# A change to a kernel

A Trainium2 kernel in Tile. Each change is traced through the code before it is run; then its result is given, and at the end why.

## The inputs

From the reference program:

~~~python
D_MODEL = 2048
BATCH = 1
SEQ = 256
DEPTH = 1
HEAD_DIM = 128
N_ATTN_HEADS = 8
ATTN_WIDTH = N_ATTN_HEADS * HEAD_DIM
N_CONV_GROUPS = 8
CONV_CH = N_CONV_GROUPS * HEAD_DIM
MIX_WIDTH = ATTN_WIDTH + CONV_CH
IN_COLS = 3 * ATTN_WIDTH + 2 * CONV_CH
CONV_K = 31
MOBA_BLOCK = 256
MOBA_TOPK = 3
Q_CHUNK = 128
D_FF = -(-8 * D_MODEL // (3 * 256)) * 256
N_MOD = 6
RMS_EPS = 1e-6
LN_EPS = 1e-5
NEG_INF = -1e30
CHUNK = 64
N_META = 16
D_ATTN = D_MODEL // 2
ATTN_HEADS = D_ATTN // HEAD_DIM
POOL_WINDOWS = (2, 4, 8, 16)
N_POOL_GROUPS = len(POOL_WINDOWS)
D_POOL = D_MODEL // 2
POOL_GROUP_DIM = D_POOL // N_POOL_GROUPS
D_FF_2 = 11 * D_MODEL // 4
CONV_WIDTH = 3
Q_BLOCK = 128
EPS = 1e-6
SPLIT_SIZES = (D_ATTN, D_ATTN, D_ATTN, ATTN_HEADS, D_POOL, D_MODEL, D_MODEL)
SPLIT_IDX = tuple(int(i) for i in np.cumsum(SPLIT_SIZES)[:-1])
D_IN = sum(SPLIT_SIZES)
F_OFF = 3 * D_ATTN
_drawn_inputs = setup_inputs
def setup_inputs(seed=0):
    out = dict(first_inputs(seed))
    for name, value in second_inputs(seed + 1).items():
        if name != "x":
            out[name + "_2"] = value
    return out
def setup_inputs(seed=0):
    import zlib
    import numpy as np
    out = dict(_drawn_inputs(seed))
    spreads = {}
    factors = {'mix_pre_g': 7.378,
     'mix_post_g': 7.185,
     'conv_b': 4.908,
     'conv_ln_g': 7.377,
     'conv_ln_b': 8.0,
     'ffn_pre_g': 5.957,
     'ffn_post_g': 7.903,
     'mix_pre_g_2': 3.217,
     'mix_post_g_2': 11.642,
     'ffn_pre_g_2': 9.057,
     'ffn_conv_b_2': 21.383,
     'ffn_post_g_2': 65.15}
    for name, (base, spread) in spreads.items():
        noise = np.random.default_rng([zlib.crc32(name.encode()), seed]).standard_normal(out[name].shape)
        drawn = base * np.exp(spread * noise) if base else spread * noise
        out[name] = __import__('jax').numpy.asarray(drawn.astype(out[name].dtype))
    for name, factor in factors.items():
        out[name] = (out[name] * factor).astype(out[name].dtype)
    return out
~~~

## The kernel

This version passes the check below. Parts that the changes do not touch are left out, as marked.

~~~python
from contextlib import ExitStack
import concourse.bass as bass
import concourse.tile as tile
from concourse import mybir
from concourse._compat import with_exitstack
F32 = mybir.dt.float32
FR = mybir.dt.float32r
BF = mybir.dt.bfloat16
AF = mybir.ActivationFunctionType
ALU = mybir.AluOpType
AX = mybir.AxisListType
D = 2048
KT = D // 128
S = 256
H = 8
HD = 128
CK = 31
DFF = 5632
FT = DFF // 128
NM = 16
L2 = NM + S
SCALE = HD ** -0.5
RMS_EPS = 1e-6
LN_EPS = 1e-5
NEG = -1e30
KO1 = 6
KO2 = 6
QKB = 3.6
WOB = 2.9
THIRDS = ((0, 4), (4, 8), (8, 11))
def _columns(spec):
    off, at = 0, {}
    for name, n in spec:
        at[name] = slice(off, off + n)
        off += n
    return at, off
C1, NC1 = _columns((
    ("ident", 128), ("ada_b", 96), ("mix_pre", 16), ("mix_post", 16),
))
C2, NC2 = _columns((
    ("mask", L2), ("conv_w", 8 * CK), ("conv_b", 8), ("ln_g", 8), ("ln_b", 8),
    ("ffn_pre", 16), ("ffn_post", 16),
    ("mix_pre_2", 16), ("mix_post_2", 16), ("ffn_pre_2", 16),
    ("bq", 8), ("bk", 8), ("bv", 8), ("bu", 8), ("bga", 16), ("bgp", 16), ("bf", 1),
    ("pool_scale", 8), ("conv_w_2", 3 * 88), ("conv_b_2", 88), ("meta_last", 32), ("meta_mask", NM),
))
@with_exitstack
def tile_two_blocks(ctx: ExitStack, tc: tile.TileContext, x, c, col1, col2, meta_t, ada, w_in_ko, w_in_t,
                    w_v, w_out_1, ffn_ko_1, ffn_half_1, ffn_up_1, ffn_dn_1, w_in_ko_2, w_f_2, w_in_t_2, pool_w_2,
                    w_gates_2, w_po_2, w_out_2, post_rows_2, ffn_ko_2, ffn_up_2, ffn_dn_2, out):
    nc = tc.nc
    cst = ctx.enter_context(tc.tile_pool(name="cst", bufs=1))
    slab = ctx.enter_context(tc.tile_pool(name="slab", bufs=1))
    wp = ctx.enter_context(tc.tile_pool(name="wp", bufs=4))
    tp = ctx.enter_context(tc.tile_pool(name="tp", bufs=4))
    sp = ctx.enter_context(tc.tile_pool(name="sp", bufs=4))
    ps = ctx.enter_context(tc.tile_pool(name="ps", bufs=1, space=bass.MemoryType.PSUM))
    V, A, PE = nc.vector, nc.scalar, nc.tensor
    def acc():
        return ps.tile([128, 512], F32, name="acc", tag="acc", bufs=6)
    def small_ps():
        return ps.tile([128, 512], F32, name="sps", tag="sps", bufs=2)
    def tmp():
        return tp.tile([128, 512], F32, name="tmp", tag="tmp")
    def col(n=2):
        return sp.tile([128, n], F32, name=f"col{n}", tag=f"col{n}")
    def take(tag):
        return slab.tile([128, 4352], F32, name=tag, tag=tag)
    def view(t, k, n, off=0):
        return t[:, off:off + k * n].rearrange("p (k n) -> p k n", n=n)
    def raw(src, n):
        t = wp.tile([128, 2048], F32, name="raw", tag="raw")
        nc.sync.dma_start(t[:, :n], src)
        return t
    def split(src, n):
        hi = wp.tile([128, 1024], FR, name="whi", tag="whi", bufs=3)
        lo = wp.tile([128, 1024], FR, name="wlo", tag="wlo", bufs=3)
        A.copy(hi[:, :n], src)
        V.tensor_sub(lo[:, :n], src, hi[:, :n].bitcast(F32))
        return hi, lo
    def split_act(hi, lo, src):
        A.copy(hi.bitcast(FR), src)
        V.tensor_sub(lo.bitcast(FR), src, hi)
    def mm3(o, wh, wl, xh, xl, start, stop):
        PE.matmul(o, lhsT=wh, rhs=xh, start=start, stop=False)
        PE.matmul(o, lhsT=wh, rhs=xl, start=False, stop=False)
        PE.matmul(o, lhsT=wl, rhs=xh, start=False, stop=stop)
    bgq, debt = [], [0.0]
    def later(cost, f):
        bgq.append((cost, f))
    def bg(us):
        debt[0] = min(debt[0] + us, us) if not bgq else debt[0] + us
        while bgq and debt[0] > 0:
            cost, f = bgq.pop(0)
            debt[0] -= cost
            f()
    def bg_all():
        while bgq:
            bgq.pop(0)[1]()
        debt[0] = 0.0
    def gemm_t(o, src, xh, xl, k0=0, nk=16):
        r = raw(src, nk * 128)
        for h in range(0, nk, 8):
            hi, lo = split(r[:, h * 128:(h + 8) * 128], 1024)
            for i in range(8):
                k = k0 + h + i
                s = slice(i * 128, i * 128 + 128)
                mm3(o, hi[:, s], lo[:, s], xh(k), xl(k), h + i == 0, h + i == nk - 1)
    def gemm_t32(o, src, x):
        r = raw(src, 2048)
        for k in range(KT):
            PE.matmul(o, lhsT=r[:, k * 128:k * 128 + 128], rhs=x[:, k], start=k == 0, stop=k == KT - 1)
    def gemm_n(o0, o1, src, xh, xl, ks, start, stop):
        r = raw(src, 2048)
        for h in range(2):
            hi, lo = split(r[:, h * 1024:(h + 1) * 1024], 1024)
            for i in range(2):
                k = ks[2 * h + i]
                s = slice(i * 512, i * 512 + 512)
                st = start and h + i == 0
                sp_ = stop and h == 1 and i == 1
                for t, o in ((0, o0), (1, o1)):
                    q = slice(t * 128, t * 128 + 128)
                    PE.matmul(o, lhsT=xh(k)[:, q], rhs=hi[:, s], start=st, stop=False)
                    PE.matmul(o, lhsT=xh(k)[:, q], rhs=lo[:, s], start=False, stop=False)
                    PE.matmul(o, lhsT=xl(k)[:, q], rhs=hi[:, s], start=False, stop=sp_)
    k1 = cst.tile([128, NC1], F32, name="k1")
    k2 = cst.tile([128, NC2], F32, name="k2")
    X = cst.tile([128, 2, D], F32, name="X")
    cb = cst.tile([128, D], F32, name="cb")
    ones = cst.tile([128, 128], F32, name="ones")
    mean_c = cst.tile([128, 128], F32, name="mean_c")
    mhalf = cst.tile([128, 16], F32, name="mhalf")
    junk_v = cst.tile([128, 512], BF, name="junk_v")
    junk_a = cst.tile([128, 512], BF, name="junk_a")
    hm = cst.tile([128, KT, NM], F32, name="hm")
    crow = wp.tile([128, 2048], F32, name="raw", tag="raw")
    nc.sync.dma_start(crow[0:1], c)
    nc.sync.dma_start(k1, col1)
    for t in range(2):
        for h in range(2):
            nc.sync.dma_start(X[:, t, h * 1024:(h + 1) * 1024], x[t, :, h * 1024:(h + 1) * 1024])
    V.memset(ones, 1.0)
# ... lines 144 to 146 left out
    def kc(name):
        return k1[:, C1[name]] if name in C1 else k2[:, C2[name]]
    ada_b = kc("ada_b").rearrange("p (m k) -> p m k", k=16)
    def rsqrt(o, ss, n, eps):
        m = col(16)
        w = ss.shape[1]
        V.tensor_scalar(m[:, :w], ss, 1.0 / n, eps, op0=ALU.mult, op1=ALU.add)
        nc.gpsimd.tensor_tensor(o, m[:, :w], mhalf[:, :w], op=ALU.pow)
    def diag(rs):
        d = tp.tile([128, 2, 128], F32, name="diag", tag="diag", bufs=2)
        for t in range(2):
            V.tensor_scalar(d[:, t], ident, rs[:, t:t + 1], None, op0=ALU.mult)
        return d
    def sumsq_x(ss):
        for t in range(2):
            for q in range(4):
                A.activation(junk_a, X[:, t, q * 512:(q + 1) * 512], AF.Square, accum_out=ss[:, t, q:q + 1])
    def rstd_of(ss, n=D):
        s2, rs = col(2), col(2)
        V.tensor_reduce(s2, ss, axis=AX.X, op=ALU.add)
        rsqrt(rs, s2, n, RMS_EPS)
        return rs
    def ss_tile():
        return sp.tile([128, 2, 4], F32, name="ss4", tag="ss4")
    def norm_t(d, k):
        p = small_ps()
        for t in range(2):
            PE.matmul(p[:, t * 128:t * 128 + 128], lhsT=X[:, t, k * 128:k * 128 + 128], rhs=d[:, t],
                      start=True, stop=True)
        return p[:, :256]
    def ada_acc(m, k, o):
        r = raw(ada[m, k], 2048)
        for q in range(4):
            s = slice(q * 512, q * 512 + 512)
            V.scalar_tensor_tensor(junk_v, r[:, s], 1.0, cb[:, s], op0=ALU.mult, op1=ALU.mult,
                                   accum_out=o[:, q:q + 1])
    def scale_shift(msc, msh, gname, k, s):
        a = sp.tile([128, 2, 4], F32, name="ada4", tag="ada4")
        def end():
            ada_acc(msh, k, a[:, 1])
            r = col(2)
            V.tensor_reduce(r, a, axis=AX.X, op=ALU.add)
            V.tensor_add(s[:, 1:2], r[:, 1:2], ada_b[:, msh, k:k + 1])
            V.tensor_add(r[:, 0:1], r[:, 0:1], ada_b[:, msc, k:k + 1])
            V.scalar_tensor_tensor(s[:, 0:1], r[:, 0:1], 1.0, kc(gname)[:, k:k + 1], op0=ALU.add, op1=ALU.mult)
        return (lambda: ada_acc(msc, k, a[:, 0])), end
    def scsh():
        return sp.tile([128, 2], F32, name="scsh", tag="scsh", bufs=18)
    def gain_rows(G, m, post):
        ga = sp.tile([128, KT, 4], F32, name="gacc", tag="gacc", bufs=1)
        gc = sp.tile([128, KT], F32, name="gcol", tag="gcol", bufs=1)
        def one(k):
            ada_acc(m, k, ga[:, k])
        def chunk(q):
            s = slice(4 * q, 4 * q + 4)
            V.tensor_reduce(gc[:, s], ga[:, s], axis=AX.X, op=ALU.add)
            V.tensor_add(gc[:, s], gc[:, s], ada_b[:, m, s])
            V.tensor_mul(gc[:, s], gc[:, s], kc(post)[:, s])
            rows_from(G, gc, q)
        for q in range(4):
            for k in range(4 * q, 4 * q + 4):
                later(2.5, lambda k=k: one(k))
            later(1.2, lambda q=q: chunk(q))
    def rows_from(G, gc, q):
        d4 = tmp()
        for i in range(4):
            V.tensor_scalar(d4[:, i * 128:i * 128 + 128], ident, gc[:, 4 * q + i:4 * q + i + 1], None, op0=ALU.mult)
        p = small_ps()
        PE.matmul(p, lhsT=ones, rhs=d4, start=True, stop=True)
        A.copy(G[:, q * 512:(q + 1) * 512], p)
    def residual(yg, ssy):
        rs = rstd_of(ssy)
        ssx = ss_tile()
        for t in range(2):
            for q in range(4):
                s = slice(q * 512, q * 512 + 512)
                V.scalar_tensor_tensor(X[:, t, s], yg[:, t, s], rs[:, t:t + 1], X[:, t, s],
                                       op0=ALU.mult, op1=ALU.add)
                A.activation(junk_a, X[:, t, s], AF.Square, accum_out=ssx[:, t, q:q + 1])
        return ssx
    ssx = ss_tile()
    sumsq_x(ssx)
    for q in range(4):
        p = small_ps()
        PE.matmul(p, lhsT=ones[0:1, :], rhs=crow[0:1, q * 512:(q + 1) * 512], start=True, stop=True)
        A.activation(cb[:, q * 512:(q + 1) * 512], p, AF.Silu)
    dg = diag(rstd_of(ssx))
    HA, HB = take("HA"), take("HB")
    hh, hl = view(HA, KT, 256), view(HB, KT, 256)
    Cb = take("C")
    h32 = view(Cb, KT, 256)
    Bb = take("B")
    upad = view(Bb, 8, 286)
    V.memset(upad[:, :, 0:30], 0.0)
    Ab = take("A")
    cy = view(Ab, 8, 256)
    vt = view(Ab, 2, 1024, 2048)
    def hhf(k):
        return hh[:, k].bitcast(FR)
    def hlf(k):
        return hl[:, k].bitcast(FR)
    def h_tile(k, s, dgt):
        p = norm_t(dgt, k)
        V.tensor_scalar(h32[:, k], p, s[:, 0:1], s[:, 1:2], op0=ALU.mult, op1=ALU.add)
        split_act(hh[:, k], hl[:, k], h32[:, k])
    def glu(i, p):
        sg = tmp()
        A.activation(sg[:, :256], p[:, 256:], AF.Sigmoid)
        V.tensor_mul(upad[:, i, 30:], sg[:, :256], p[:, :256])
    cw = kc("conv_w").rearrange("p (i k) -> p i k", k=CK)
    def conv_taps(i, t0, t1):
        for t in range(t0, t1):
            u = upad[:, i, t:t + 256]
            if t == 0:
                V.tensor_scalar(cy[:, i], u, cw[:, i, 0:1], kc("conv_b")[:, i:i + 1], op0=ALU.mult, op1=ALU.add)
            else:
                V.scalar_tensor_tensor(cy[:, i], u, cw[:, i, t:t + 1], cy[:, i], op0=ALU.mult, op1=ALU.add)
    def conv_queue(i):
        for t0 in range(0, CK, 8):
            later(3.1, lambda t0=t0: conv_taps(i, t0, min(CK, t0 + 8)))
    accs = [acc() for _ in range(KO1)]
    for k in range(KT):
        s = scsh()
        for f in scale_shift(1, 0, "mix_pre", k, s):
            f()
        if k == 0:
            nc.sync.dma_start(k2, col2)
        h_tile(k, s, dg)
        w = raw(w_in_ko[k], 12 * 128)
        for i in range(KO1):
            for g in range(2):
                o = (2 * i + g) * 128
                PE.matmul(accs[i][:, g * 256:g * 256 + 256], lhsT=w[:, o:o + 128], rhs=h32[:, k],
                          start=k == 0 and g == 0, stop=k == KT - 1 and g == 1)
    for i in range(KO1):
        glu(i, accs[i])
        conv_queue(i)
    for i in range(KO1, 8):
        p = acc()
        for g in range(2):
            gemm_t32(p[:, g * 256:g * 256 + 256], w_in_t[2 * (i - KO1) + g], h32)
            bg(6.0)
        glu(i, p)
        conv_queue(i)
    for n in range(2):
        o = [acc(), acc()]
        for kq in range(4):
            w = raw(w_v[n, kq], 2048)
            for i in range(4):
                k = 4 * kq + i
                for t in range(2):
                    PE.matmul(o[t], lhsT=h32[:, k, t * 128:t * 128 + 128], rhs=w[:, i * 512:i * 512 + 512],
                              start=k == 0, stop=k == KT - 1)
            bg(6.5)
        for t in range(2):
            A.copy(vt[:, t, n * 512:n * 512 + 512], o[t])
    mh, ml = {}, {}
    def mix_slabs():
        mh[0], ml[0] = view(take("C"), KT, 256), view(take("D"), KT, 256)
    def ln_mean():
        p = small_ps()
        for i in range(8):
            PE.matmul(p[:, :256], lhsT=mean_c, rhs=cy[:, i], start=i == 0, stop=i == 7)
        for i in range(8):
            V.tensor_sub(cy[:, i], cy[:, i], p[:, :256])
    def ln_rest():
        p = small_ps()
        for i in range(8):
            sq = tmp()
            A.activation(sq[:, :256], cy[:, i], AF.Square)
            for t in range(2):
                PE.matmul(p[:, t:t + 1], lhsT=sq[:, t * 128:t * 128 + 128], rhs=ones[:, 0:1],
                          start=i == 0 and t == 0, stop=i == 7 and t == 1)
        rs = col(2)
        rsqrt(rs, p[:, 0:2], 1024, LN_EPS)
        d = diag(rs)
        pb = small_ps()
        PE.matmul(pb[:, :256], lhsT=ones, rhs=d, start=True, stop=True)
        rb = tmp()
        A.copy(rb[:, :256], pb[:, :256])
        for i in range(8):
            t = tmp()
            V.tensor_mul(t[:, :256], cy[:, i], rb[:, :256])
            A.activation(t[:, 256:], t[:, :256], AF.Silu, scale=kc("ln_g")[:, i:i + 1], bias=kc("ln_b")[:, i:i + 1])
            split_act(mh[0][:, 8 + i], ml[0][:, 8 + i], t[:, 256:])
    mix_slabs()
    later(3.0, ln_mean)
    later(6.0, ln_rest)
    sc2 = [scsh() for _ in range(KT)]
    have = []
    def sc2_queue(k):
        a, b = scale_shift(4, 3, "ffn_pre", k, sc2[k])
        later(2.6, a)
        later(2.6, b)
        later(0.0, lambda: have.append(k))
    for k in range(8):
        sc2_queue(k)
    mask = kc("mask")
    m1 = mask[:, 16:272]
    def softmax(s_ap, o_ap, msk, cq=None):
        n = s_ap.shape[0]
        if cq is None:
            V.scalar_tensor_tensor(o_ap, s_ap, SCALE, msk, op0=ALU.mult, op1=ALU.add)
        else:
            V.scalar_tensor_tensor(o_ap, s_ap, cq, msk, op0=ALU.add, op1=ALU.add)
        prob(o_ap, n)
    def prob(o_ap, n):
        mx, sm = col(1), col(1)
        mx, sm = mx[:n], sm[:n]
        V.tensor_reduce(mx, o_ap, axis=AX.X, op=ALU.max, negate=True)
        A.activation(o_ap, o_ap, AF.Exp, bias=mx, accum_out=sm)
        V.reciprocal(sm, sm)
        A.activation(o_ap, o_ap, AF.Copy, scale=sm)
    def attn_head(h, qt, kt):
        p = small_ps()
        PE.matmul(p[:, 0:128], lhsT=qt[:, 0:128], rhs=kt[:, 0:128], start=True, stop=True)
        PE.matmul(p[:, 128:384], lhsT=qt[:, 128:256], rhs=kt, start=True, stop=True)
        s = tmp()
        softmax(p[:, 0:128], s[:, 0:128], m1[:, 128:256])
        softmax(p[:, 128:384], s[:, 128:384], m1)
        pt = small_ps()
        for i in range(3):
            PE.transpose(pt[:, i * 128:i * 128 + 128], s[:, i * 128:i * 128 + 128], ident)
        pts = tmp()
        A.copy(pts[:, :384], pt[:, :384])
        po = small_ps()
        hs = slice(h * 128, h * 128 + 128)
        PE.matmul(po[:, 0:256], lhsT=vt[:, 0, hs], rhs=pts[:, 0:256], start=True, stop=False)
        PE.matmul(po[:, 128:256], lhsT=vt[:, 1, hs], rhs=pts[:, 256:384], start=False, stop=True)
        split_act(mh[0][:, h], ml[0][:, h], po[:, :256])
    qk = view(Bb, 8, 256, 8 * 286)
    for h in range(H):
        p = acc()
        j = 2 * (8 - KO1) + 2 * h
        for g in range(2):
            gemm_t(p[:, g * 256:g * 256 + 256], w_in_t[j + g], hhf, hlf)
            bg(QKB)
        qt, kt = qk[:, 2 * (h % 4)], qk[:, 2 * (h % 4) + 1]
        A.copy(qt, p[:, :256])
        A.copy(kt, p[:, 256:])
        attn_head(h, qt, kt)
    while len(bgq) > 24:
        bgq.pop(0)[1]()
    left, bgq[:] = bgq[:], []
    y = view(take("A"), 2, D)
    G = take("B")
    gain_rows(G, 2, "mix_post")
    bgq += left
    ssy = ss_tile()
    def mhf(k):
        return mh[0][:, k].bitcast(FR)
    def mlf(k):
        return ml[0][:, k].bitcast(FR)
    def y_out(y, G, o, t, n, ssy):
        s = slice(n * 512, n * 512 + 512)
        A.activation(junk_a, o, AF.Square, accum_out=ssy[:, t, n:n + 1])
        V.tensor_mul(y[:, t, s], o, G[:, s])
    for n in range(4):
        o = [acc(), acc()]
        order = (0, 2, 3, 1)
        for i, kq in enumerate(order):
            gemm_n(o[0], o[1], w_out_1[n, kq], mhf, mlf, range(4 * kq, 4 * kq + 4), i == 0, i == 3)
            bg(WOB)
        for t in range(2):
            y_out(y, G, o[t], t, n, ssy)
    def down(src, ah, al, y, k0, k1, base, first, last, G, ssy, us=0.0):
        for n in range(4):
            o = [acc(), acc()]
            for kq in range(k0, k1):
                gemm_n(o[0], o[1], src[n, kq], ah, al, range(4 * kq - base, 4 * kq - base + 4), kq == k0, kq == k1 - 1)
                bg(us)
            s = slice(n * 512, n * 512 + 512)
            for t in range(2):
                if first:
                    A.copy(y[:, t, s], o[t])
                elif not last:
                    V.tensor_add(y[:, t, s], y[:, t, s], o[t])
                else:
                    V.tensor_add(y[:, t, s], y[:, t, s], o[t])
                    A.activation(junk_a, y[:, t, s], AF.Square, accum_out=ssy[:, t, n:n + 1])
                    V.tensor_mul(y[:, t, s], y[:, t, s], G[:, s])
    dg = diag(rstd_of(residual(y, ssy)))
    HA, HB = take("HA"), take("HB")
    hh, hl = view(HA, KT, 256), view(HB, KT, 256)
    def ffn_h1(k):
        while k not in have:
            bgq.pop(0)[1]()
        p = norm_t(dg, k)
        t = tmp()
        V.tensor_scalar(t[:, :256], p, sc2[k][:, 0:1], sc2[k][:, 1:2], op0=ALU.mult, op1=ALU.add)
        split_act(hh[:, k], hl[:, k], t[:, :256])
    act = {}
    def actf(w):
        return lambda k: act[w][:, k].bitcast(FR)
    def swiglu(j, p, q=None):
        t = tmp()
        if q is not None:
            u = tmp()
            V.tensor_add(u, p, q)
            p = u
        A.activation(t[:, :256], p[:, :256], AF.Silu)
        V.tensor_mul(t[:, 256:], t[:, :256], p[:, 256:])
        split_act(act["h"][:, j], act["l"][:, j], t[:, 256:])
    def ahead(prod, ks, body, n=2):
        ks = list(ks)
        for k in ks[:n]:
            prod(k)
        for i, k in enumerate(ks):
            if i + n < len(ks):
                prod(ks[i + n])
            body(k)
    for k in range(8, KT):
        sc2_queue(k)
    part = [view(take(t), 8, 512) for t in ("A", "B")]
    act["h"], act["l"] = view(take("C"), 16, 256), view(take("D"), 16, 256)
    for half in range(2):
        ks = range(8 * half, 8 * half + 8)
        accs = [acc() for _ in range(KO1)]
        def body(k):
            r = raw(ffn_ko_1[k], 12 * 128)
            for h in range(2):
                hi, lo = split(r[:, h * 768:(h + 1) * 768], 768)
                for i in range(6):
                    g = i % 2
                    mm3(accs[3 * h + i // 2][:, g * 256:g * 256 + 256], hi[:, i * 128:i * 128 + 128],
                        lo[:, i * 128:i * 128 + 128], hhf(k), hlf(k), k == ks[0] and g == 0, k == ks[-1] and g == 1)
            if half == 0:
                bg(1.0)
        ahead(ffn_h1, ks, body)
        for j in range(16):
            if j < KO1:
                p = accs[j]
            else:
                p = acc()
                r = raw(ffn_half_1[half, j - KO1], 2048)
                for g in range(2):
                    hi, lo = split(r[:, g * 1024:(g + 1) * 1024], 1024)
                    for i, k in enumerate(ks):
                        mm3(p[:, g * 256:g * 256 + 256], hi[:, i * 128:i * 128 + 128], lo[:, i * 128:i * 128 + 128],
                            hhf(k), hlf(k), i == 0, i == 7)
                if half == 0:
                    bg(2.6)
            q = part[j // 8][:, j % 8]
            if half == 0:
                A.copy(q, p)
            else:
                swiglu(j, p, q)
    y = view(take("A"), 2, D)
    G = take("B")
    gain_rows(G, 5, "ffn_post")
    def meta():
        mt = tmp()
        nc.sync.dma_start(mt[:, :256], meta_t)
        sq = tmp()
        A.activation(sq[:, :256], mt[:, :256], AF.Square)
        p = small_ps()
# ... lines 503 to 506 left out
        for k in range(KT):
            V.scalar_tensor_tensor(hm[:, k], mt[:, k * 16:k * 16 + 16], kc("mix_pre_2")[:, k:k + 1], rs,
                                   op0=ALU.mult, op1=ALU.mult)
    later(8.0, meta)
    ssy = ss_tile()
    for ti, (k0, k1_) in enumerate(THIRDS):
        if ti:
            act["h"], act["l"] = view(take("C"), 16, 256), view(take("D"), 16, 256)
            for j in range(4 * k0, 4 * k1_):
                p = acc()
                for g in range(2):
                    gemm_t(p[:, g * 256:g * 256 + 256], ffn_up_1[j - 16, g], hhf, hlf)
                    bg(2.0)
                swiglu(j - 4 * k0, p)
        down(ffn_dn_1, actf("h"), actf("l"), y, k0, k1_, 4 * k0, ti == 0, ti == 2, G, ssy, 2.0)
    bg_all()
    dg = diag(rstd_of(residual(y, ssy)))
    HA, HB = take("HA"), take("HB")
    hh, hl = view(HA, KT, L2), view(HB, KT, L2)
# ... lines 526 to 528 left out
    def norm_split(k, p, g, hk, lk):
        A.activation(hk.bitcast(FR), p, AF.Copy, scale=g)
        V.scalar_tensor_tensor(lk.bitcast(FR), p, g, hk, op0=ALU.mult, op1=ALU.subtract)
    def from14(k):
        return hh[:, k, 14:].bitcast(FR)
    def from14l(k):
        return hl[:, k, 14:].bitcast(FR)
# ... lines 536 to 543 left out
    accs = [acc() for _ in range(KO2)]
    def body(k):
        r = raw(w_in_ko_2[k], 768)
        hi, lo = split(r[:, :768], 768)
        for i in range(KO2):
            mm3(accs[i][:, :L2], hi[:, i * 128:i * 128 + 128], lo[:, i * 128:i * 128 + 128], hhf(k), hlf(k),
                k == 0, k == KT - 1)
    ahead(lambda k: norm_split(k, norm_t(dg, k), gp2[:, k:k + 1], hh[:, k, 16:], hl[:, k, 16:]), range(KT), body)
    def u_out(i, p):
        A.activation(up2[(i // 2) % 2][:, i % 2, 16:], p[:, :L2], AF.Identity, bias=kc("bu")[:, i:i + 1])
# ... lines 554 to 571 left out
    rw = raw(pool_w_2, 2048)
    def pool_mm(g, hi, lo):
        dh, dl = dsplit[g % 2]
        for n in range(2):
            p = acc()
            for k in range(2):
                o = ((g % 2) * 2 + k) * 256 + n * 128
                mm3(p[:, :258], hi[:, o:o + 128], lo[:, o:o + 128], dh[:, k].bitcast(FR), dl[:, k].bitcast(FR),
                    k == 0, k == 1)
            i = 2 * g + n
            norm_split(i, p[:, :258], kc("pool_scale")[:, i:i + 1], plh[:, i], pll[:, i])
    fb = view(take("B"), 2, 528)[0:8]
    ncT = sp.tile([8, L2], F32, name="ncT", tag="ncT", bufs=1)
    nck = sp.tile([128, 2, 8], F32, name="nck", tag="nck", bufs=1)
# ... lines 586 to 622 left out
    Bb = take("B")
    vk = view(Bb, 2, 1024)
    vm = Bb[0:16, 2048:3072]
    def v_out(h, p):
        t = tmp()
        A.activation(t[:, :L2], p[:, :L2], AF.Identity, bias=kc("bv")[:, h:h + 1])
        q = small_ps()
        for i in range(2):
            PE.transpose(q[:, i * 128:i * 128 + 128], t[:, 16 + 128 * i:144 + 128 * i], ident)
        PE.transpose(q[0:16, 256:384], t[:, 0:16], ident)
        hs = slice(h * 128, h * 128 + 128)
        A.copy(vk[:, :, hs], q[:, 0:256].rearrange("p (t d) -> p t d", d=128))
        A.copy(vm[:, hs], q[0:16, 256:384])
# ... lines 636 to 645 left out
    bqs = sp.tile([128, 8], F32, name="bqs", tag="bqs", bufs=1)
# ... lines 647 to 671 left out
        hs = slice(h * 128, h * 128 + 128)
# ... lines 673 to 676 left out
    def attn_meta():
# ... lines 678 to 680 left out
        cd = sp.tile([8, 8, 2], F32, name="cd", tag="cd", bufs=1)
# ... lines 682 to 713 left out
    def plane(t):
        return lambda k: t[:, k].bitcast(FR)
# ... lines 716 to 718 left out
        ga = tmp()
# ... lines 720 to 733 left out
    G = take("HA")
    nc.sync.dma_start(G[:, :D], bass.AP(tensor=post_rows_2.tensor, offset=post_rows_2.offset, ap=[[0, 128], [1, D]]))
    y = view(take("D"), 2, D)
    ym = sp.tile([128, KT, 2], F32, name="ym", tag="ym", bufs=1)
# ... lines 738 to 752 left out
    def col_rms(src):
        sq = sp.tile([128, 2, KT], F32, name="sq2", tag="sq2", bufs=1)
        s2 = col(2)
        V.tensor_mul(sq, src.rearrange("p k t -> p t k"), src.rearrange("p k t -> p t k"))
        V.tensor_reduce(s2, sq, axis=AX.X, op=ALU.add)
        p = small_ps()
        PE.matmul(p[:, 0:2], lhsT=ones, rhs=s2, start=True, stop=True)
        rs = col(2)
        rsqrt(rs, p[:, 0:2], D, RMS_EPS)
        return rs.rearrange("p (o t) -> p o t", o=1).to_broadcast([128, KT, 2])
    def gcol(name):
        return kc(name).rearrange("p (k o) -> p k o", o=1).to_broadcast([128, KT, 2])
# ... lines 765 to 771 left out
    dg = diag(rstd_of(residual(y, ssy)))
    HA, HB = take("HA"), take("HB")
    hh, hl = view(HA, KT, 258), view(HB, KT, 258)
    split_act(hh[:, :, 0:2], hl[:, :, 0:2], ym)
    fp2 = kc("ffn_pre_2")
    cw2 = kc("conv_w_2").rearrange("p (j k) -> p j k", k=3)
    def conv3(o, p, j):
        A.activation(o, p[:, 0:256], AF.Identity, scale=cw2[:, j, 0:1], bias=kc("conv_b_2")[:, j:j + 1])
        V.scalar_tensor_tensor(o, p[:, 1:257], cw2[:, j, 1:2], o, op0=ALU.mult, op1=ALU.add)
        V.scalar_tensor_tensor(o, p[:, 2:258], cw2[:, j, 2:3], o, op0=ALU.mult, op1=ALU.add)
    def geglu(j, slot, pg, pv):
        t = tmp()
        conv3(t[:, :256], pg, j)
        A.activation(t[:, :256], t[:, :256], AF.Gelu_apprx_tanh)
        conv3(t[:, 256:], pv, FT + j)
        V.tensor_mul(t[:, 256:], t[:, 256:], t[:, :256])
        split_act(act["h"][:, slot], act["l"][:, slot], t[:, 256:])
    accs = [acc() for _ in range(KO2)]
    def body(k):
        r = raw(ffn_ko_2[k], 768)
        hi, lo = split(r[:, :768], 768)
        for i in range(KO2):
            mm3(accs[i][:, :258], hi[:, i * 128:i * 128 + 128], lo[:, i * 128:i * 128 + 128], hhf(k), hlf(k),
                k == 0, k == KT - 1)
    ahead(lambda k: norm_split(k, norm_t(dg, k), fp2[:, k:k + 1], hh[:, k, 2:], hl[:, k, 2:]), range(KT), body)
    y = view(take("C"), 2, D)
    G = take("D")
    nc.sync.dma_start(G[:, :D], bass.AP(tensor=post_rows_2.tensor, offset=post_rows_2.offset + D, ap=[[0, 128], [1, D]]))
    ssy = ss_tile()
    for ti, (k0, k1_) in enumerate(THIRDS):
        act["h"], act["l"] = view(take("A"), 16, 256), view(take("B"), 16, 256)
        for j in range(4 * k0, 4 * k1_):
            if j < KO2 // 2:
                pg, pv = accs[2 * j], accs[2 * j + 1]
            else:
                pg, pv = acc(), acc()
                gemm_t(pg[:, :258], ffn_up_2[j - KO2 // 2, 0], hhf, hlf)
                gemm_t(pv[:, :258], ffn_up_2[j - KO2 // 2, 1], hhf, hlf)
            geglu(j, j - 4 * k0, pg, pv)
        down(ffn_dn_2, actf("h"), actf("l"), y, k0, k1_, 4 * k0, ti == 0, ti == 2, G, ssy)
    rs = rstd_of(ssy)
    for t in range(2):
        for q in range(2):
            s = slice(q * 1024, q * 1024 + 1024)
            V.scalar_tensor_tensor(X[:, t, s], y[:, t, s], rs[:, t:t + 1], X[:, t, s], op0=ALU.mult, op1=ALU.add)
            nc.sync.dma_start(out[t, :, s], X[:, t, s])
def _stationary(w):
    k, n = w.shape
    return w.reshape(k // 128, 128, n // 128, 128).transpose(2, 1, 0, 3)
def _moving(w):
    k, n = w.shape
    return w.reshape(k // 512, 4, 128, n // 512, 512).transpose(3, 0, 2, 1, 4)
def _cols(v):
    return v.reshape(-1, 128).T
def _layout(a):
    import numpy as np
    def z(*shape):
        return np.zeros(shape, np.float32)
    o = {}
    o["x"] = a["x"].reshape(2, 128, D)
    o["c"] = a["c"].reshape(1, D)
    mask = np.where(np.arange(L2)[None, :] - 144 <= np.arange(128)[:, None], 0.0, NEG).astype(np.float32)
    b2 = a["b_in_2"][0]
    mm = z(128, NM)
# ... lines 836 to 838 left out
    vals = {
        "ident": np.eye(128, dtype=np.float32), "ada_b": _cols(a["ada_b"][0]),
        "mix_pre": _cols(a["mix_pre_g"][0]), "mix_post": _cols(a["mix_post_g"][0]),
        "mask": mask,
        "conv_w": a["conv_w"][0].reshape(CK, 8, 128).transpose(2, 1, 0).reshape(128, -1),
        "conv_b": _cols(a["conv_b"][0]), "ln_g": _cols(a["conv_ln_g"][0]), "ln_b": _cols(a["conv_ln_b"][0]),
        "ffn_pre": _cols(a["ffn_pre_g"][0]), "ffn_post": _cols(a["ffn_post_g"][0]),
# ... lines 846 to 849 left out
        "pool_scale": _cols(a["pool_scale_2"][0]),
        "conv_w_2": a["ffn_conv_w_2"][0].reshape(3, 88, 128).transpose(2, 1, 0).reshape(128, -1),
        "conv_b_2": _cols(a["ffn_conv_b_2"][0]),
        "meta_mask": mm,
        "meta_last": a["meta_tokens_2"][14:16].reshape(2, KT, 128).transpose(2, 1, 0).reshape(128, -1),
    }
    o["col1"] = np.concatenate([vals[n] for n in C1], axis=1)
    o["col2"] = np.concatenate([vals[n] for n in C2], axis=1)
    o["meta_t"] = a["meta_tokens_2"].reshape(NM, KT, 128).transpose(2, 1, 0).reshape(128, -1)
    o["ada"] = a["ada_w"][0].reshape(D, 6, KT, 128).transpose(1, 2, 3, 0)
    w = _stationary(a["w_in"][0])
    wq, wk, wa, wg = w[0:8], w[8:16], w[24:32], w[32:40]
    ag = np.stack([wa, wg], axis=1)
    o["w_in_ko"] = ag[:KO1].transpose(3, 2, 0, 1, 4).reshape(KT, 128, -1)
    qk = np.stack([wq, wk], axis=1)
    o["w_in_t"] = np.concatenate([ag[KO1:].reshape(-1, 128, D), qk.reshape(-1, 128, D)])
    o["w_v"] = _moving(a["w_in"][0][:, 2048:3072]).reshape(2, 4, 128, 2048)
    o["w_out_1"] = _moving(a["w_out"][0]).reshape(4, 4, 128, 2048)
    gu = np.stack([_stationary(a["w_gate"][0]), _stationary(a["w_up"][0])], axis=1)
    o["ffn_ko_1"] = gu[:KO1].transpose(3, 2, 0, 1, 4).reshape(KT, 128, -1)
    o["ffn_half_1"] = gu[KO1:16].reshape(16 - KO1, 2, 128, 2, 8, 128).transpose(3, 0, 2, 1, 4, 5).reshape(2, 16 - KO1, 128, 2048)
    o["ffn_up_1"] = gu[16:].reshape(FT - 16, 2, 128, 2048)
    o["ffn_dn_1"] = _moving(a["w_down"][0]).reshape(4, 11, 128, 2048)
    w2 = a["w_in_2"][0]
    u = _stationary(w2[:, 3080:4104])
    o["w_in_ko_2"] = u[:KO2].transpose(2, 1, 0, 3).reshape(KT, 128, -1)
    f = z(D, 128)
    f[:, :H] = w2[:, 3072:3080]
    o["w_f_2"] = _stationary(f).reshape(128, 2048)
    q, k, v = (_stationary(w2[:, i * 1024:(i + 1) * 1024]).reshape(8, 128, 2048) for i in range(3))
    o["w_in_t_2"] = np.concatenate([u[KO2:].reshape(-1, 128, 2048), v, np.stack([q, k], axis=1).reshape(16, 128, 2048)])
    o["pool_w_2"] = a["pool_w_2"][0].reshape(4, 2, 128, 256).transpose(2, 0, 1, 3).reshape(128, 2048)
    ga, gp = (_stationary(w2[:, i:i + D]).reshape(KT, 128, 2048) for i in (4104, 6152))
    o["w_gates_2"] = np.stack([ga, gp], axis=1)
    ao, po = (_stationary(a[n][0]).reshape(KT, 128, 1024) for n in ("w_attn_o_2", "w_pool_o_2"))
    o["w_po_2"] = np.concatenate([po, ao], axis=2)
    o["w_out_2"] = _stationary(a["w_out_2"][0]).reshape(KT, 128, 2048)
    o["post_rows_2"] = np.stack([a["mix_post_g_2"][0], a["ffn_post_g_2"][0]])
    up = _stationary(a["w_ffn_up_2"][0])
    gv = np.stack([up[:FT], up[FT:]], axis=1)
    o["ffn_ko_2"] = gv[:KO2 // 2].transpose(3, 2, 0, 1, 4).reshape(KT, 128, -1)
    o["ffn_up_2"] = gv[KO2 // 2:].reshape(FT - KO2 // 2, 2, 128, 2048)
    o["ffn_dn_2"] = _moving(a["w_ffn_down_2"][0]).reshape(4, 11, 128, 2048)
    return o
_INS = ["x", "c", "col1", "col2", "meta_t", "ada", "w_in_ko", "w_in_t", "w_v", "w_out_1", "ffn_ko_1", "ffn_half_1", "ffn_up_1",
        "ffn_dn_1", "w_in_ko_2", "w_f_2", "w_in_t_2", "pool_w_2", "w_gates_2", "w_po_2", "w_out_2", "post_rows_2",
        "ffn_ko_2", "ffn_up_2", "ffn_dn_2"]
_OUTS = [((2, 128, D), "float32")]
def kernel(**inputs):
    import numpy as _np
    import concourse.bacc as _bacc
    import concourse.tile as _tile
    from concourse import mybir as _mybir
    from concourse.bass_utils import run_bass_kernel_spmd as _run
# ... lines 904 to 906 left out
    for name in _INS:
        a = _np.ascontiguousarray(laid[name])
        arrays[f"in_{name}_dram"] = a
        args.append(nc.dram_tensor(f"in_{name}_dram", a.shape, _mybir.dt.from_np(a.dtype), kind="ExternalInput").ap())
    for i, (shape, dtype) in enumerate(_OUTS):
        dt = _mybir.dt.from_np(_np.dtype(dtype))
        args.append(nc.dram_tensor(f"out_{i}_dram", shape, dt, kind="ExternalOutput").ap())
    with _tile.TileContext(nc) as tc:
        tile_two_blocks(tc, *args)
    r = _run(nc, [arrays], core_ids=[0])
    return r.results[0]["out_0_dram"].reshape(1, S, D)
~~~

## The check

Each version is built for the chip and then run in the instruction-level simulator with its race detector on. The run must end, and the outputs must be finite and agree with the reference within bounds. A version can fail by a data race, a semaphore race, a deadlock, NaN or inf, wrong values, a read of memory that it has not written, or a refusal by the build. The simulator fills memory that was never written with NaN and refuses most reads of bytes that still belong to an earlier tile. Tile gives a tile its slot at its first write; tiles of one tag take their slots in the order in which the code first writes them, while other ready work may be reordered; a deadlock over slots is found when the kernel is built.

## Change 1, to the kernel above

~~~diff
--- before.py
+++ after.py
@@ -25,7 +25,8 @@
 NEG = -1e30
 KO1 = 6
 KO2 = 6
-QKB = 3.6
+S1B = 3.0
+QKB = 5.5
 WOB = 2.9
 THIRDS = ((0, 4), (4, 8), (8, 11))
 def _columns(spec):
@@ -45,7 +46,7 @@
     ("pool_scale", 8), ("conv_w_2", 3 * 88), ("conv_b_2", 88), ("meta_last", 32), ("meta_mask", NM),
 ))
 @with_exitstack
-def tile_two_blocks(ctx: ExitStack, tc: tile.TileContext, x, c, col1, col2, meta_t, ada, w_in_ko, w_in_t,
+def tile_two_blocks(ctx: ExitStack, tc: tile.TileContext, x, c, col1, col2, meta_t, ada, w_in_ko, w_in_half,
                     w_v, w_out_1, ffn_ko_1, ffn_half_1, ffn_up_1, ffn_dn_1, w_in_ko_2, w_f_2, w_in_t_2, pool_w_2,
                     w_gates_2, w_po_2, w_out_2, post_rows_2, ffn_ko_2, ffn_up_2, ffn_dn_2, out):
     nc = tc.nc
@@ -131,7 +132,7 @@
     ones = cst.tile([128, 128], F32, name="ones")
     mean_c = cst.tile([128, 128], F32, name="mean_c")
     mhalf = cst.tile([128, 16], F32, name="mhalf")
-    junk_v = cst.tile([128, 512], BF, name="junk_v")
+    junk_v = cst.tile([128, 1024], BF, name="junk_v")
     junk_a = cst.tile([128, 512], BF, name="junk_a")
     hm = cst.tile([128, KT, NM], F32, name="hm")
     crow = wp.tile([128, 2048], F32, name="raw", tag="raw")
@@ -176,12 +177,12 @@
         return p[:, :256]
     def ada_acc(m, k, o):
         r = raw(ada[m, k], 2048)
-        for q in range(4):
-            s = slice(q * 512, q * 512 + 512)
+        for q in range(2):
+            s = slice(q * 1024, q * 1024 + 1024)
             V.scalar_tensor_tensor(junk_v, r[:, s], 1.0, cb[:, s], op0=ALU.mult, op1=ALU.mult,
                                    accum_out=o[:, q:q + 1])
     def scale_shift(msc, msh, gname, k, s):
-        a = sp.tile([128, 2, 4], F32, name="ada4", tag="ada4")
+        a = sp.tile([128, 2, 2], F32, name="ada2", tag="ada2")
         def end():
             ada_acc(msh, k, a[:, 1])
             r = col(2)
@@ -193,7 +194,7 @@
     def scsh():
         return sp.tile([128, 2], F32, name="scsh", tag="scsh", bufs=18)
     def gain_rows(G, m, post):
-        ga = sp.tile([128, KT, 4], F32, name="gacc", tag="gacc", bufs=1)
+        ga = sp.tile([128, KT, 2], F32, name="gacc", tag="gacc", bufs=1)
         gc = sp.tile([128, KT], F32, name="gcol", tag="gcol", bufs=1)
         def one(k):
             ada_acc(m, k, ga[:, k])
@@ -231,16 +232,16 @@
         PE.matmul(p, lhsT=ones[0:1, :], rhs=crow[0:1, q * 512:(q + 1) * 512], start=True, stop=True)
         A.activation(cb[:, q * 512:(q + 1) * 512], p, AF.Silu)
     dg = diag(rstd_of(ssx))
-    HA, HB = take("HA"), take("HB")
-    hh, hl = view(HA, KT, 256), view(HB, KT, 256)
-    Cb = take("C")
-    h32 = view(Cb, KT, 256)
+    h32 = view(take("C"), KT, 256)
+    hs = take("D")
+    hh, hl = view(hs, 8, 256), view(hs, 8, 256, 2048)
     Bb = take("B")
     upad = view(Bb, 8, 286)
     V.memset(upad[:, :, 0:30], 0.0)
     Ab = take("A")
     cy = view(Ab, 8, 256)
     vt = view(Ab, 2, 1024, 2048)
+    p_ag, p_qk = view(take("HA"), 8, 512), view(take("HB"), 8, 512)
     def hhf(k):
         return hh[:, k].bitcast(FR)
     def hlf(k):
@@ -248,11 +249,13 @@
     def h_tile(k, s, dgt):
         p = norm_t(dgt, k)
         V.tensor_scalar(h32[:, k], p, s[:, 0:1], s[:, 1:2], op0=ALU.mult, op1=ALU.add)
-        split_act(hh[:, k], hl[:, k], h32[:, k])
+        if k < 8:
+            split_act(hh[:, k], hl[:, k], h32[:, k])
     def glu(i, p):
-        sg = tmp()
-        A.activation(sg[:, :256], p[:, 256:], AF.Sigmoid)
-        V.tensor_mul(upad[:, i, 30:], sg[:, :256], p[:, :256])
+        t, sg = tmp(), tmp()
+        V.tensor_add(t, p_ag[:, i], p)
+        A.activation(sg[:, :256], t[:, 256:], AF.Sigmoid)
+        V.tensor_mul(upad[:, i, 30:], sg[:, :256], t[:, :256])
     cw = kc("conv_w").rearrange("p (i k) -> p i k", k=CK)
     def conv_taps(i, t0, t1):
         for t in range(t0, t1):
@@ -265,7 +268,7 @@
         for t0 in range(0, CK, 8):
             later(3.1, lambda t0=t0: conv_taps(i, t0, min(CK, t0 + 8)))
     accs = [acc() for _ in range(KO1)]
-    for k in range(KT):
+    for k in range(8):
         s = scsh()
         for f in scale_shift(1, 0, "mix_pre", k, s):
             f()
@@ -277,32 +280,63 @@
             for g in range(2):
                 o = (2 * i + g) * 128
                 PE.matmul(accs[i][:, g * 256:g * 256 + 256], lhsT=w[:, o:o + 128], rhs=h32[:, k],
-                          start=k == 0 and g == 0, stop=k == KT - 1 and g == 1)
+                          start=k == 0 and g == 0, stop=k == 7 and g == 1)
     for i in range(KO1):
-        glu(i, accs[i])
-        conv_queue(i)
-    for i in range(KO1, 8):
+        A.copy(p_ag[:, i], accs[i])
+    def h_later(k):
+        s = scsh()
+        a, b = scale_shift(1, 0, "mix_pre", k, s)
+        later(2.4, a)
+        later(2.4, b)
+        later(0.8, lambda: h_tile(k, s, dg))
+    for k in range(8, KT):
+        h_later(k)
+    for j in range(10):
         p = acc()
+        r = raw(w_in_half[j], 2048)
         for g in range(2):
-            gemm_t32(p[:, g * 256:g * 256 + 256], w_in_t[2 * (i - KO1) + g], h32)
-            bg(6.0)
+            hi, lo = split(r[:, g * 1024:(g + 1) * 1024], 1024)
+            for k in range(8):
+                mm3(p[:, g * 256:g * 256 + 256], hi[:, k * 128:k * 128 + 128], lo[:, k * 128:k * 128 + 128],
+                    hhf(k), hlf(k), k == 0, k == 7)
+        A.copy(p_ag[:, KO1 + j] if j < 8 - KO1 else p_qk[:, j - (8 - KO1)], p)
+        bg(S1B)
+    for n in range(2):
+        o = [acc(), acc()]
+        for kq in range(2):
+            gemm_n(o[0], o[1], w_v[n, kq], hhf, hlf, range(4 * kq, 4 * kq + 4), kq == 0, kq == 1)
+            bg(S1B)
+        for t in range(2):
+            A.copy(vt[:, t, n * 512:n * 512 + 512], o[t])
+    bg_all()
+    def half_pair(p, j):
+        r = raw(w_in_half[10 + j], 2048)
+        for g in range(2):
+            for k in range(8):
+                o = (g * 8 + k) * 128
+                PE.matmul(p[:, g * 256:g * 256 + 256], lhsT=r[:, o:o + 128], rhs=h32[:, 8 + k],
+                          start=k == 0, stop=k == 7)
+    for i in range(8):
+        p = acc()
+        half_pair(p, i)
         glu(i, p)
         conv_queue(i)
+        bg(5.5)
+    mh, ml = {}, {}
+    mh[0], ml[0] = view(take("HA"), KT, 256), view(take("D"), KT, 256)
     for n in range(2):
         o = [acc(), acc()]
-        for kq in range(4):
-            w = raw(w_v[n, kq], 2048)
+        for kq in range(2):
+            w = raw(w_v[n, 2 + kq], 2048)
             for i in range(4):
-                k = 4 * kq + i
+                k = 8 + 4 * kq + i
                 for t in range(2):
                     PE.matmul(o[t], lhsT=h32[:, k, t * 128:t * 128 + 128], rhs=w[:, i * 512:i * 512 + 512],
-                              start=k == 0, stop=k == KT - 1)
-            bg(6.5)
+                              start=k == 8, stop=k == KT - 1)
+            bg(5.8)
         for t in range(2):
-            A.copy(vt[:, t, n * 512:n * 512 + 512], o[t])
-    mh, ml = {}, {}
-    def mix_slabs():
-        mh[0], ml[0] = view(take("C"), KT, 256), view(take("D"), KT, 256)
+            s = slice(n * 512, n * 512 + 512)
+            V.tensor_add(vt[:, t, s], vt[:, t, s], o[t])
     def ln_mean():
         p = small_ps()
         for i in range(8):
@@ -329,7 +363,6 @@
             V.tensor_mul(t[:, :256], cy[:, i], rb[:, :256])
             A.activation(t[:, 256:], t[:, :256], AF.Silu, scale=kc("ln_g")[:, i:i + 1], bias=kc("ln_b")[:, i:i + 1])
             split_act(mh[0][:, 8 + i], ml[0][:, 8 + i], t[:, 256:])
-    mix_slabs()
     later(3.0, ln_mean)
     later(6.0, ln_rest)
     sc2 = [scsh() for _ in range(KT)]
@@ -374,16 +407,14 @@
         PE.matmul(po[:, 0:256], lhsT=vt[:, 0, hs], rhs=pts[:, 0:256], start=True, stop=False)
         PE.matmul(po[:, 128:256], lhsT=vt[:, 1, hs], rhs=pts[:, 256:384], start=False, stop=True)
         split_act(mh[0][:, h], ml[0][:, h], po[:, :256])
-    qk = view(Bb, 8, 256, 8 * 286)
+    qk = view(Bb, 4, 512, 8 * 286)
     for h in range(H):
         p = acc()
-        j = 2 * (8 - KO1) + 2 * h
-        for g in range(2):
-            gemm_t(p[:, g * 256:g * 256 + 256], w_in_t[j + g], hhf, hlf)
-            bg(QKB)
-        qt, kt = qk[:, 2 * (h % 4)], qk[:, 2 * (h % 4) + 1]
-        A.copy(qt, p[:, :256])
-        A.copy(kt, p[:, 256:])
+        half_pair(p, 8 + h)
+        t = qk[:, h % 4]
+        V.tensor_add(t, p_qk[:, h], p)
+        qt, kt = t[:, :256], t[:, 256:]
+        bg(QKB)
         attn_head(h, qt, kt)
     while len(bgq) > 24:
         bgq.pop(0)[1]()
@@ -860,9 +891,10 @@
     w = _stationary(a["w_in"][0])
     wq, wk, wa, wg = w[0:8], w[8:16], w[24:32], w[32:40]
     ag = np.stack([wa, wg], axis=1)
-    o["w_in_ko"] = ag[:KO1].transpose(3, 2, 0, 1, 4).reshape(KT, 128, -1)
+    o["w_in_ko"] = ag[:KO1].transpose(3, 2, 0, 1, 4).reshape(KT, 128, -1)[:8]
     qk = np.stack([wq, wk], axis=1)
-    o["w_in_t"] = np.concatenate([ag[KO1:].reshape(-1, 128, D), qk.reshape(-1, 128, D)])
+    pr = np.concatenate([ag, qk]).reshape(16, 2, 128, 2, 8, 128).transpose(3, 0, 2, 1, 4, 5).reshape(2, 16, 128, 2048)
+    o["w_in_half"] = np.concatenate([pr[0, KO1:], pr[1]])
     o["w_v"] = _moving(a["w_in"][0][:, 2048:3072]).reshape(2, 4, 128, 2048)
     o["w_out_1"] = _moving(a["w_out"][0]).reshape(4, 4, 128, 2048)
     gu = np.stack([_stationary(a["w_gate"][0]), _stationary(a["w_up"][0])], axis=1)
@@ -891,7 +923,7 @@
     o["ffn_up_2"] = gv[KO2 // 2:].reshape(FT - KO2 // 2, 2, 128, 2048)
     o["ffn_dn_2"] = _moving(a["w_ffn_down_2"][0]).reshape(4, 11, 128, 2048)
     return o
-_INS = ["x", "c", "col1", "col2", "meta_t", "ada", "w_in_ko", "w_in_t", "w_v", "w_out_1", "ffn_ko_1", "ffn_half_1", "ffn_up_1",
+_INS = ["x", "c", "col1", "col2", "meta_t", "ada", "w_in_ko", "w_in_half", "w_v", "w_out_1", "ffn_ko_1", "ffn_half_1", "ffn_up_1",
         "ffn_dn_1", "w_in_ko_2", "w_f_2", "w_in_t_2", "pool_w_2", "w_gates_2", "w_po_2", "w_out_2", "post_rows_2",
         "ffn_ko_2", "ffn_up_2", "ffn_dn_2"]
 _OUTS = [((2, 128, D), "float32")]
~~~

### Trace

1. Hunks, in order.
   - Constants: `S1B = 3.0` is new; `QKB` goes from 3.6 to 5.5; `WOB` stays 2.9.
   - `w_in_t` becomes `w_in_half`, in the signature, `_layout` and `_INS`.
   - `junk_v` doubles to 1024 bf16. `ada_acc` makes two trips of 1024 columns; tag `ada4` becomes `ada2`; `gacc` becomes [128,16,2].
   - Slabs: `hh`/`hl` hold eight planes in D; `p_ag` is in HA and `p_qk` in HB. `h_tile` splits only for k < 8; `glu` adds `p_ag`.
   - The K-outer loop stops at k = 7. Tiles 8..15 are queued by `h_later`. Half products are spilled, then completed by `half_pair`; v is treated likewise.
   - `mh[0]` moves from C to HA; `mix_slabs` goes.
   - `qk` becomes four planes of 512. One `bg(QKB)` per head replaces two.
   - Host: `w_in_ko` keeps 8 tiles; `w_in_half` has 10 + 16 rows.

2. Do the new weights match their readers? `pr` has axes [half, pair, p, g, k, n], reshaped to (2,16,128,2048). Rows j = 0,1 of `w_in_half` are half 0 of ag 6,7; j = 2..9 are half 0 of qk 0..7, stored to `p_qk[:, 0..7]`. `half_pair(p, i)` reads row 10+i, ag i of half 1; `half_pair(p, 8 + h)` reads row 18+h, last 25. Column `(g * 8 + k) * 128` ends at 2048. The layout agrees.

3. Do the accumulation flags hold? In the K-outer loop one start per bank comes at k=0, g=0, and g=1 finds clear bits. In `half_pair` g=0 finishes before g=1 starts; the Trainium skill's PSUM page states that `first_mm` clears bits over the bank, not data, so columns 0:256 survive. The v halves start at k == 8 in banks of their own. No partial sum is lost.

4. `ada_acc`: `o` is [128,2] and q = 0,1 fill it. `tensor_reduce` over [128,2,2] gives [128,2]; over [128,4,2] it gives `gc[:, s]`. `junk_v` [128,1024] matches `r[:, s]`. `junk_v` grows by 1 KiB per partition. Closed.

5. New elementwise operands: `V.tensor_add(t, p_ag[:, i], p)`, the `p_qk` add and the `vt` add each take one PSUM input and one SBUF input, all fp32, with SBUF outputs. That respects the PSUM page's limit of one PSUM tensor input for a VectorE instruction.

6. Slab reuse. `hs` in D is last read by the first v loop, with k at most 7, before `ml[0]` is written. `p_ag` in HA is last read by `glu(7)`, before `mh[0]` is written. `h32` in C is read through head 7, and C is next written in the FFN. `p_qk` in HB is finished before the FFN's `hh`/`hl`. `qk` ends at 2288 + 2048 = 4336 of 4352. There is no overlap or slot cycle.

7. Are h tiles 8..15 complete before `half_pair`? The queue has 24 entries totalling 44.8; 14 calls of `bg(3.0)` give 42.0. `bg_all()` drains the rest and sets `debt[0] = 0.0`. All of `h32` is written. `dg` is not rebound before then, and eight plus eight `scsh` tiles are finished before `sc2` writes its own.

8. The queue is a Python budget, so writers are emitted only when popped. Do conv and LN finish before `w_out_1`? Run the debt from 0.
   - i=0: four entries of 3.1, `bg(5.5)`: 5.5, 2.4, -0.7, two popped.
   - i=1: 4.8 to -1.4, two. i=2: 4.1 to -2.1, two. i=3: 3.4 to -2.8, two.
   - i=4: 2.7 to -0.4, one. i=5: 5.1 to -1.1, two. i=6: 4.4 to -1.8, two. i=7: 3.7 to -2.5, two.
   
   Fifteen of 32 are gone. Second v loop: 4 × 5.8 = 23.2, so 20.7 of budget pops seven (21.7). Debt is -1.0, with ten conv entries left.

9. QK loop: the queue is ten conv (31.0), `ln_mean` 3.0, `ln_rest` 6.0, then eight times (2.6, 2.6, 0.0). Budget is -1.0 + 8 × 5.5 = 43.0. Cumulative cost is 40.0 after `ln_rest`, 42.6 after the first `a`, still below 43.0, and 45.2 after `b`. The queue stops with debt -2.2. Conv and LN are emitted, so `mh[0]` is complete. Remaining entries are 24 - 2 = 22, so `while len(bgq) > 24` pops nothing, and nothing resets the debt.

10. Does the gain row `G` exist when `y_out` reads it? `G = take("B")` is a new tile. Its only writer is `A.copy(G[:, q * 512:(q + 1) * 512], p)` in `rows_from`, called by the queued `chunk(q)`. Ahead of chunk 0 stand four `one(k)` of 2.5 each. For n = 0 four calls of `bg(WOB)` precede `y_out`:
   - -2.2 + 2.9 = 0.7, pop `one(0)`, -1.8.
   - 1.1, pop `one(1)`, -1.4.
   - 1.5, pop `one(2)`, -1.0.
   - 1.9, pop `one(3)`, -0.6.
   
   The queue stops there; `chunk(0)` stays queued. Then `y_out(y, G, o[t], t, 0, ssy)` emits `V.tensor_mul(y[:, t, s], o, G[:, s])` over `G[:, 0:512]`, with no write of that tile emitted.

11. Does the same arithmetic accept the version before? There, 2 × 12 + 52 = 76 pops 25 conv entries (77.5). With 16 × 3.6 = 57.6 the total is 133.6; cost reaches 99.2 + 9 + 4 × 5.2 + 2.6 = 131.6, then 134.2. Debt is -0.6. Four `WOB` give 11.0, above the 10.0 ahead of chunk 0, so it is popped. The threshold is a debt above -1.6; the old code meets it and -2.2 does not.

12. Could scheduling rescue it? A dependency can only be drawn from a write already traced. `chunk(0)` is traced after the first `y_out`, so it becomes a later write. No schedule supplies the data.

    Later trips: n = 1 has -2.2 + 23.2 = 21.0 of budget against 21.2 ahead of chunk 1, so that chunk misses too. For n = 2, 32.6 exceeds 32.4 and chunk 2 is popped. For n = 3, 44.2 exceeds 43.6. Two of four column blocks are read early.

13. Weighing: layout, flags, slab lifetimes and operands close. The certain fault is the queue budget: `G[:, 0:512]` is read before its first write, on every schedule, whether the build notices a tile without a slot or the simulator meets unwritten bytes. NaN in `y` would be only its consequence. The forecast is a read of memory never written.

Verdict before the run: it reads memory that it has not written, or goes out of bounds (chance of passing: 3 in 100).

### Result

The version read memory that it had not written, or went out of bounds.

~~~text
RuntimeError: Attempt to read data for sbuf tensor B_2340 (id: 320) accessed memory that's potentially conflicting with
  - B_125 (line 69, id: 24)
~~~

## Trying a fix

Step 10 found this fault: `B_2340` is the `G = take("B")` that `y_out` reads before `chunk(0)` is emitted, and `B_125` is the earlier B slab of `upad` and `qk`, which still holds those bytes. The repair must force each chunk out before its reader.

~~~diff
--- before.py
+++ after.py
@@ -439,4 +439,6 @@
             gemm_n(o[0], o[1], w_out_1[n, kq], mhf, mlf, range(4 * kq, 4 * kq + 4), i == 0, i == 3)
             bg(WOB)
+        while len(bgq) > len(left) + 15 - 5 * n:
+            bgq.pop(0)[1]()
         for t in range(2):
             y_out(y, G, o[t], t, n, ssy)
~~~

`gain_rows` queues five entries per chunk ahead of `left`, so the loop leaves at most 15, 10, 5 and 0 of them before the four reads. Only `chunk(0)` needs forcing; the later budget then reaches the others. No tile is added. The final `down` over `ffn_dn_1` has far more budget before it reads its `G`. What remains is a hidden value error or race in the first half, which the trace found closed. Chance of passing: 88 in 100.

The patched version passed the check.

The pass confirms that emitting the gain chunks before `y_out` removes the failure. The guard cures the fault: by the code it forces only `chunk(0)`, without charging its 1.2 to `debt[0]`, and the budget reaches the other three chunks. The change stays whole. The last `down` over `ffn_dn_1` still relies on budget alone for its `G`; the count leaves ample margin there. The patched version was not run on a chip.

## Why change 1 failed

By the code, a queued helper is traced only when it is popped, and Tile draws a read's dependency only on a write that was traced before it. Before the change, no guard protected the read. The leftover debt of -0.6 happened to be enough.

A chip would be harmed too: by the code the multiply precedes the gain's write, so `y` gets stale values (not run).

The trace in hindsight. The forecast was right. Step 10 decided it, resting on the debt of -2.2 from steps 8 and 9; the counts of steps 8 to 12 hold when recounted.

The result settles the doubt left in step 13: the read was refused because the bytes may conflict with an earlier B tile, and no NaN was reported first. The message does not say which column block was read, so the second early block of step 12 was not shown by a run of its own. By the code, the patched version traces the write of all four blocks before their reads.

To carry over. When a change alters the entries of a queue of deferred emitters, their costs or the calls that drain it, carry the leftover debt to every consumer and check that the entry writing its tile is popped before the read is traced, unless an explicit guard forces it.
